# A change to a kernel

A Trainium2 kernel in raw Bass. Each change is traced through the code before it is run; then its result is given, and at the end why.

## The inputs

From the reference program:

~~~python
D_MODEL = 1024
BATCH = 1
SEQ = 256
DEPTH = 2
HEAD_DIM = 64
CHUNK = 64
Q_BLOCK = 128
N_HEADS_A = 8
N_HEADS_B = 8
N_HEADS_C = 8
N_HEADS_D = 8
N_KV_D = 2
LEFT_CHUNKS_C = 8
REL_CLIP = 128
WINDOW_D = 128
WINDOW_CHUNKS_D = WINDOW_D // CHUNK
D_FF = 2816
D_PLE = 256
EPS = 1e-6
NEG = -1e30
A_W = N_HEADS_A * HEAD_DIM
B_W = N_HEADS_B * HEAD_DIM
C_W = N_HEADS_C * HEAD_DIM
D_W = N_HEADS_D * HEAD_DIM
KV_W = N_KV_D * HEAD_DIM
MIX_EVEN = A_W + B_W
MIX_ODD = C_W + D_W
IN_EVEN = 3 * A_W + N_HEADS_A + 3 * B_W
IN_ODD = 3 * C_W + D_W + 2 * KV_W
kernel_name = 'hybrid_streaming_fox_sb_chunk_swa'
_drawn_inputs = setup_inputs
def setup_inputs(seed: int = 0) -> dict:
    key = jax.random.key(seed)
    ks = jax.random.split(key, 24)
    f32 = jnp.float32
    ne = (DEPTH + 1) // 2
    no = DEPTH // 2
    def w(k, shape, fan_in):
        return jax.random.normal(k, shape, f32) * fan_in ** -0.5
    def gain(k, shape):
        return 1.0 + 0.01 * jax.random.normal(k, shape, f32)
    return {
        'x': jax.random.normal(ks[0], (BATCH, SEQ, D_MODEL), f32),
        'p': jax.random.normal(ks[1], (DEPTH, BATCH, SEQ, D_PLE), f32),
        'ln_ffn1': gain(ks[2], (DEPTH, D_MODEL)),
        'w_ffn1_gu': w(ks[3], (DEPTH, D_MODEL, 2 * D_FF), D_MODEL),
        'w_ffn1_down': w(ks[4], (DEPTH, D_FF, D_MODEL), D_FF),
        'ln_mix': gain(ks[5], (DEPTH, D_MODEL)),
        'w_in_even': w(ks[6], (ne, D_MODEL, IN_EVEN), D_MODEL),
        'b_forget': 1.0 + 5.0 * jax.random.uniform(ks[7], (ne, N_HEADS_A), f32),
        'w_out_even': w(ks[8], (ne, MIX_EVEN, D_MODEL), MIX_EVEN),
        'w_in_odd': w(ks[9], (no, D_MODEL, IN_ODD), D_MODEL),
        'rel_bias': 0.1 * jax.random.normal(ks[10], (no, N_HEADS_C, 2 * REL_CLIP + 1), f32),
        'sinks': 0.5 * jax.random.normal(ks[11], (no, N_HEADS_D), f32),
        'w_out_odd': w(ks[12], (no, MIX_ODD, D_MODEL), MIX_ODD),
        'ln_ffn2': gain(ks[13], (DEPTH, D_MODEL)),
        'w_ffn2_gu': w(ks[14], (DEPTH, D_MODEL, 2 * D_FF), D_MODEL),
        'w_ffn2_down': w(ks[15], (DEPTH, D_FF, D_MODEL), D_FF),
        'ln_ple': gain(ks[16], (DEPTH, D_MODEL)),
        'w_ple_gate': w(ks[17], (DEPTH, D_MODEL, D_MODEL), D_MODEL),
        'w_ple_proj': w(ks[18], (DEPTH, D_PLE, D_MODEL), D_PLE),
        'ln_final': gain(ks[19], (D_MODEL,)),
    }
def setup_inputs(seed=0):
    import zlib
    import numpy as np
    out = dict(_drawn_inputs(seed))
    spreads = {}
    factors = {'ln_ffn1': 8.0,
     'ln_mix': 8.0,
     'rel_bias': 31.774,
     'sinks': 7.806,
     'ln_ffn2': 8.0,
     'ln_ple': 64.0,
     'ln_final': 32.215}
    for name, (base, spread) in spreads.items():
        noise = np.random.default_rng([zlib.crc32(name.encode()), seed]).standard_normal(out[name].shape)
        drawn = base * np.exp(spread * noise) if base else spread * noise
        out[name] = __import__('jax').numpy.asarray(drawn.astype(out[name].dtype))
    for name, factor in factors.items():
        out[name] = (out[name] * factor).astype(out[name].dtype)
    return out
~~~

## The kernel

This version passes the check below. Parts that the changes do not touch are left out, as marked.

~~~python
from contextlib import ExitStack
import concourse.bass as bass
from concourse import mybir
ALU = mybir.AluOpType
ACT = mybir.ActivationFunctionType
AX_X = mybir.AxisListType.X
F32 = mybir.dt.float32
F32R = mybir.dt.float32r
BF16 = mybir.dt.bfloat16
I32 = mybir.dt.int32
P = 128
D_MODEL, SEQ, D_FF, D_PLE, DEPTH = 1024, 256, 2816, 256, 2
HD = 64
HEADS = 8
GROUP_W = HEADS * HD
CHUNK = 64
REL_CLIP = 128
KD = D_MODEL // P
KF = D_FF // P
KPLE = D_PLE // P
TOK = SEQ // P
EPS = 1e-6
BIG = 1e30
RING = 4
CH = KD * 256
CH_DOWN = (KF // 2) * P
LOGITS = 3 * P
MAGIC = 0x5F3759DF
NO_SIGN = 0x7FFFFFFF
SCALE = HD ** -0.5
class Phase:
    def __init__(self, kind, layer, which, c0, chunks, units):
        self.kind, self.layer, self.which, self.c0, self.chunks = kind, layer, which, c0, chunks
# ... lines 34 to 36 left out
    for layer in range(DEPTH):
        for kind, which, chunks, unit in (
            ("gu", 0, 2 * KF // 2, CH // 2), ("down", 0, 2 * KD, CH_DOWN // 2),
            ("in", 0, 12 if layer == 0 else 9, CH // 2), ("out", 0, 4, CH // 2),
            ("gu", 1, 2 * KF // 2, CH // 2), ("down", 1, 2 * KD, CH_DOWN // 2),
            ("proj", 0, 1, CH // 2), ("gate", 0, 4, CH // 2),
        ):
# ... lines 44 to 46 left out
def in_tiles(layer):
    tiles = []
    chunk = 0
    for group in range(2):
        neg = not (layer == 0 and group == 1)
        scale = -SCALE if neg else SCALE
# ... lines 53 to 62 left out
        for what in "qkv":
            for j in range(2):
                for n in range(2):
                    if what == "v":
                        tiles.append((chunk, 0, "v", (group, j, n), 1.0))
                    else:
                        tiles.append((chunk, n * P, what, 4 * group + 2 * j + n, scale if what == "q" else 1.0))
                chunk += 1
    return tiles
PLE_TILES = [("p", m) for m in range(KD)] + [("g", m) for m in range(KD)]
# ... lines 73 to 79 stand in the diff
            T += KD
        elif ph.kind == "in":
            tiles = in_tiles(ph.layer)
            ends += [T + sum(t[0] <= r for t in tiles) for r in range(ph.chunks)]
            T += len(tiles)
        elif ph.kind == "out":
            ends += [T + KD + 2 * r + 2 for r in range(ph.chunks)]
            T += 2 * KD
# ... lines 88 to 96 left out
def trunk(nc, x, p, ln_ffn1, w_ffn1_gu, w_ffn1_down, ln_mix, w_in_even, b_forget, w_out_even, w_in_odd,
# ... lines 98 to 101 left out
    for ph in phases:
# ... lines 103 to 109 left out
    with ExitStack() as ctx:
        def sb(name, shape, dt):
            return ctx.enter_context(nc.sbuf_tensor(name, shape, dt))
        def sem(name):
            return ctx.enter_context(nc.semaphore(name))
        xT = sb("xT", [P, KD, SEQ], F32)
        xsA = sb("xsA", [P, KD, 2, SEQ], F32R)
        raw = sb("raw", [P, RING, CH], F32)
        wsp = sb("wsp", [P, RING, 2, CH], F32R)
        with ExitStack() as region:
            osp = region.enter_context(nc.sbuf_tensor("osp", [P, KD, 2, SEQ], F32R))
            qT = region.enter_context(nc.sbuf_tensor("qT", [P, 8, SEQ], F32))
            kT = region.enter_context(nc.sbuf_tensor("kT", [P, 8, SEQ], F32))
            vN = region.enter_context(nc.sbuf_tensor("vN", [P, TOK, 2 * GROUP_W], F32))
        with ExitStack() as region:
            hankel = region.enter_context(nc.sbuf_tensor("hankel", [P, HEADS, 257], F32))
        with ExitStack() as region:
            xin = region.enter_context(nc.sbuf_tensor("xin", [P, TOK, D_MODEL], F32))
            gin = region.enter_context(nc.sbuf_tensor("gin", [P, P], F32))
            proj = region.enter_context(nc.sbuf_tensor("proj", [P, KD, SEQ], F32))
            yT = region.enter_context(nc.sbuf_tensor("yT", [P, KD, SEQ], F32))
            yN = region.enter_context(nc.sbuf_tensor("yN", [P, TOK, D_MODEL], F32))
# ... lines 132 to 135 left out
        with ExitStack() as region:
            pin = region.enter_context(nc.sbuf_tensor("pin", [P, TOK, D_PLE], F32))
            region.enter_context(nc.sbuf_tensor("pin_pad", [P, 6 * 2 * SEQ - TOK * D_PLE], F32))
            psp = region.enter_context(nc.sbuf_tensor("psp", [P, KPLE, 2, SEQ], F32R))
        bias = sb("bias", [P, HEADS, LOGITS], F32)
        probs = sb("probs", [P, 2, LOGITS], F32)
# ... lines 142 to 148 stand in the diff
        ident = sb("ident", [P, P], F32)
        cumtri = sb("cumtri", [P, 2 * P], F32)
        negtri = sb("negtri", [P, P], F32)
        negones = sb("negones", [P, P], F32)
        gains = sb("gains", [P, (4 * DEPTH + 1) * KD], F32)
        gate_n = sb("gate_n", [P, 2, SEQ], F32)
        silu = sb("silu", [P, SEQ], F32)
        hidden = sb("hidden", [P, SEQ], F32)
        tile_s = sb("tile_s", [P, SEQ], F32)
# ... lines 158 to 163 stand in the diff
        nhalf = sb("nhalf", [P, 2], F32)
        rcol = sb("rcol", [P, 2], F32)
        rtmp = sb("rtmp", [P, 2], F32)
        wf_raw = sb("wf_raw", [P, KD, HEADS], F32)
        wf = sb("wf", [P, 2, KD, HEADS], F32R)
        bf = sb("bf", [P, HEADS], F32)
        nsink = sb("nsink", [P, HEADS], F32)
        fl = sb("fl", [P, TOK, HEADS], F32)
# ... lines 172 to 178 left out
        ps = ctx.enter_context(nc.psum_tensor("ps", [P, 8, 512], F32))
        BANK_S, BANK_PT, BANK_F = 4, 6, 7
        BANK_O = (3, 7)
        BANK_COL, BANK_ROW = 7, 6
        landed = [sem(f"landed{s}") for s in range(RING)]
# ... lines 184 to 190 stand in the diff
        gains_t, gains_ready = sem("gains_t"), sem("gains_ready")
        gu_cross, gu_sum, gu_norm = sem("gu_cross"), sem("gu_sum"), sem("gu_norm")
        gu_silu, gu_prod, gu_hi, gu_lo = sem("gu_silu"), sem("gu_prod"), sem("gu_hi"), sem("gu_lo")
        resid, xs_hi, xs_lo = sem("resid"), sem("xs_hi"), sem("xs_lo")
        sq_ready, sq_added = sem("sq_ready"), sem("sq_added")
        col_done, row_done = sem("col_done"), sem("row_done")
        nstep, rcol_ready, rdiag_ready, rstd_ready = sem("nstep"), sem("rcol_ready"), sem("rdiag_ready"), sem("rstd_ready")
        qk_ready, v_ready = sem("qk_ready"), sem("v_ready")
        f_biased = sem("f_biased")
# ... lines 200 to 206 stand in the diff
        exp_done, pt_done, pt_ready = sem("exp_done"), sem("pt_done"), sem("pt_ready")
        sb_abs, sb_e, sb_log, sb_sp, incl_done, sb_a = sem("sb_abs"), sem("sb_e"), sem("sb_log"), sem("sb_sp"), sem("incl_done"), sem("sb_a")
        norm_step, probs_ready, pv_done = sem("norm_step"), sem("probs_ready"), sem("pv_done")
        os_hi, os_lo = sem("os_hi"), sem("os_lo")
# ... lines 211 to 218 stand in the diff
            col = (norm % 4) * DEPTH * KD + (norm // 4) * KD + m if norm < 4 * DEPTH else 4 * DEPTH * KD + m
            return gains[:, col:col + 1]
        def stream(norm):
            return xsB if norm == 4 else xsA
        heads = [(layer, group, h) for layer in range(DEPTH) for group in range(2) for h in range(HEADS)]
# ... lines 224 to 226 left out
        def head_q(g):
            _, group, h = heads[g]
# ... lines 229 to 242 left out
        def in_units(ph, n):
            tiles = IN_TILES[ph.layer]
            ends = n + 1 == len(tiles) or tiles[n + 1][0] > tiles[n][0]
# ... lines 246 to 263 left out
        def weight_source(ph, r):
            i = ph.layer
            if ph.kind == "gu":
                w = (w_ffn1_gu, w_ffn2_gu)[ph.which]
                pair, up = r
                return w[i].rearrange("(k p) n -> p k n", p=P)[:, :, bass.ds(pair * 256 + up * D_FF, 256)]
            if ph.kind == "down":
                w = (w_ffn1_down, w_ffn2_down)[ph.which]
                m, half = r
                return w[i].rearrange("(k p) n -> p k n", p=P)[:, half * (KF // 2):(half + 1) * (KF // 2), bass.ds(m * P, P)]
            if ph.kind == "in":
                w = (w_in_even, w_in_odd)[i]
                if i == 1 and r >= 6:
                    r = (8, 6, 7)[r - 6]
                col = r * 256 + (HEADS if i == 0 and r >= 6 else 0)
                return w[0].rearrange("(k p) n -> p k n", p=P)[:, :, col:col + 256]
            if ph.kind == "out":
                w = (w_out_even, w_out_odd)[i]
                return w[0].rearrange("(k p) n -> p k n", p=P)[:, :, r * 256:(r + 1) * 256]
            if ph.kind == "gate":
                return w_ple_gate[i].rearrange("(k p) n -> p k n", p=P)[:, :, r * 256:(r + 1) * 256]
            return w_ple_proj[i].rearrange("(k p) n -> p k n", p=P)
        block = ctx.enter_context(nc.Block())
        @block.sync
        def _(sp):
            def load(ph, r, c, lap=0):
                if not (isinstance(lap, int) and c < RING):
# ... lines 291 to 304 stand in the diff
                    for r in range(RING):
                        load(ph, (r // 2, r % 2), c0 + r)
                    with sp.Fori(0, (ph.chunks - RING - 2) // RING) as i:
                        for r in range(RING):
                            load(ph, (2 * i + (r + RING) // 2, r % 2), c0 + RING + r, lap=i)
# ... lines 310 to 319 left out
            for half, written in enumerate((y_low, y_high)):
                for t in range(TOK):
                    sp.wait_ge(written, t + 1)
                    sl = slice(512 * half, 512 * (half + 1))
                    sp.dma_start(out_rows[:, t, sl], yN[:, t, sl]).then_inc(stored, 16)
            sp.wait_ge(stored, 2 * 16 * TOK)
        @block.gpsimd
        def _(pool):
            made = [0]
            def const(ins):
                made[0] += 1
                ins.then_inc(consts, 1)
            def settle():
                pool.wait_ge(consts, made[0])
            const(pool.memset(ident[:], 0.0))
            settle()
            diag = dict(compare_op=ALU.not_equal, base=0, pattern=[[-1, P]], channel_multiplier=1)
            const(pool.affine_select(out=ident[:], in_=ident[:], fill=1.0, **diag))
            const(pool.memset(identb[:], 0.0))
            const(pool.memset(cumtri[:], 1.0))
            const(pool.memset(negtri[:], -1.0))
# ... lines 341 to 347 stand in the diff
                                     base=0, pattern=[[1, P]], channel_multiplier=-1))
            const(pool.affine_select(out=negtri[:], in_=negtri[:], fill=0.0, compare_op=ALU.is_ge,
                                     base=0, pattern=[[-1, P]], channel_multiplier=1))
            const(pool.affine_select(out=mask_sb[:], in_=mask_sb[:], fill=-BIG, compare_op=ALU.is_gt,
                                     base=0, pattern=[[1, P]], channel_multiplier=-1))
# ... lines 353 to 360 stand in the diff
                            allow_small_or_imprecise_dtypes=True))
            const(pool.memset(rel_sb[:], 0.0))
            const(pool.memset(sqsum[:], 0.0))
# ... lines 364 to 393 stand in the diff
                if h >= 2:
                    pool.wait_ge(logits_ready, 2 * (soft_no[g - 2] + 1))
                pool.tensor_scalar(bias_swa[:, h % 2], dist_swa[:], 2.0 ** -(h + 1), None, ALU.mult).then_inc(swa_bias, 1)
            for norm in range(6, 9):
                squares(norm)
        @block.scalar
        def _(act):
            ptr = [0]
# ... lines 402 to 409 stand in the diff
                               ACT.Copy).then_inc(hi, 1)
            def phase_of(u):
                return [ph for ph in phases if ph.c0 <= u // 2][-1]
            def advance(to):
                while ptr[0] < min(to, 2 * n_chunks):
                    split_unit(ptr[0], phase_of(ptr[0]))
                    ptr[0] += 1
            state = {"T": 0}
            def hidden_step(F, T, b, f, units):
                act.wait_ge(tile_done, T)
                act.activation(cross[:], ps[:, b:b + 3:2, SEQ:], ACT.Copy).then_inc(gu_cross, 1)
# ... lines 421 to 425 left out
                act.activation(hff[:, f, 0, :], hidden[:], ACT.Copy).then_inc(gu_hi, 1)
            def gate_up(ph):
# ... lines 428 to 448 left out
                state["T"] += 2 * KF
            def next_tile():
                state["T"] += 1
                act.wait_ge(tile_done, state["T"])
            def new_stream(norm, m):
                R = KD * norm + m
# ... lines 455 to 476 stand in the diff
            act.activation(wf[:, 0], wf_raw[:], ACT.Copy).then_inc(wf_hi, 1)
            act.wait_ge(rel_ext, 1)
            act.dma_start(rel_scratch.ap(), rel_sb[:]).then_inc(rel_out, 16)
            advance(2 * RING)
            def down(ph, norm):
                for m in range(KD):
                    state["T"] += 1
                    new_stream(norm, m)
                    if m < KD - 1:
                        advance(2 * (ph.c0 + 2 * m + 6))
            def mixer_in(ph, norm):
                if ph.layer == 1:
                    act.wait_ge(tile_done, state["T"])
                    src = bass.AP(rel_scratch, 0, [[1, P], [3 * P, HEADS], [1, 257]])
                    act.dma_start(hankel[:], src).then_inc(rel_back, 16)
                for n, (chunk, col, what, idx, scale) in enumerate(IN_TILES[ph.layer]):
                    next_tile()
                    if is_v(what):
# ... lines 495 to 500 left out
                        act.activation(vN[:, t, start:start + w], ps[:, in_bank(n), 0:w], ACT.Copy,
                                       scale=rcol[:, t:t + 1]).then_inc(v_ready, 1)
                    if not slots(ph.layer, n):
                        advance(in_units(ph, n))
                    if ph.layer == 1 and (what, idx) == ("vd", 0):
# ... lines 506 to 511 stand in the diff
                        act.activation(fa[:], fa[:], ACT.Exp, scale=-1.0).then_inc(f_act, 1)
                        act.wait_ge(f_act, 1)
                        act.activation(fa[:], fa[:], ACT.Ln, bias=1.0).then_inc(f_act, 1)
                    for i in slots(ph.layer, n):
                        attention_step(ph.layer, i)
                        advance(in_units(ph, n))
            def attention_step(layer, i):
                first, n = 2 * HEADS * layer, 2 * HEADS
                g = first + i
                if i < n:
                    s, b = g % 2, soft_no[g]
                    if not is_sb[g]:
                        for t in range(TOK):
                            act.wait_ge(logits_ready, 2 * b + t + 1)
                            sl = slice(0, P) if t == 0 else slice(P, LOGITS)
                            act.activation(probs[:, s, sl], probs[:, s, sl], ACT.Exp, bias=negmax[:, s, t:t + 1],
                                           scale=-1.0, accum_out=rowsum[:, g % 4, t:t + 1]).then_inc(exp_done, 1)
                        if g >= 3 * HEADS:
                            h = heads[g][2]
                            for t in range(TOK):
                                act.activation(sinkexp[:, g % 4, t:t + 1], nsink[:, h:h + 1], ACT.Exp,
                                               bias=negmax[:, s, t:t + 1], scale=-1.0).then_inc(exp_done, 1)
                    else:
                        k = stick_no[g]
                        act.wait_ge(sb_abs, k + 1)
                        act.activation(probs[:, s], probs[:, s], ACT.Exp, scale=-1.0).then_inc(sb_e, 1)
                        act.wait_ge(sb_e, k + 1)
                        act.activation(probs[:, s], probs[:, s], ACT.Ln, bias=1.0).then_inc(sb_log, 1)
                if 1 <= i <= n and not is_sb[g - 1]:
                    b = soft_no[g - 1]
                    act.wait_ge(pt_done, b + 1)
                    if g - 1 >= 2:
                        act.wait_ge(pv_done, g - 2)
                    act.activation(probsT[:, (g - 1) % 2], ps[:, BANK_PT, 0:LOGITS], ACT.Copy).then_inc(pt_ready, 1)
                if 1 <= i <= n and is_sb[g - 1]:
                    k = stick_no[g - 1]
                    act.wait_ge(incl_done, k + 1)
                    if g - 1 >= 2:
                        act.wait_ge(pv_done, g - 2)
                    act.activation(probsT[:, (g - 1) % 2], ps[:, BANK_S + (g - 1) % 2, 0:LOGITS], ACT.Exp).then_inc(sb_a, 1)
                if 3 <= i and (g - 3) % 2 == 1:
                    pair = (g - 3) // 2
                    act.wait_ge(pv_done, 2 * pair + 2)
                    act.activation(osp[:, pair % KD, 0, :], ps[:, BANK_O[pair % 2], 0:SEQ], ACT.Copy).then_inc(os_hi, 1)
            def mixer_out(ph, norm):
# ... lines 557 to 561 left out
                act.wait_ge(pv_done, 2 * HEADS * (ph.layer + 1))
# ... lines 563 to 604 left out
        def _(dve):
            ptr = [0]
            def split_unit(u, ph, lap=0):
                c, half = u // 2, u % 2
# ... lines 609 to 614 left out
            def advance(to):
                while ptr[0] < min(to, 2 * n_chunks):
                    split_unit(ptr[0], phase_of(ptr[0]))
                    ptr[0] += 1
            state = {"T": 0, "n": 0, "o": 0, "h": 0}
            def hidden_step(F, T, b, f, units):
                dve.wait_ge(tile_done, T)
                dve.wait_ge(gu_cross, F + 1)
                dve.tensor_tensor(cross[:], ps[:, b:b + 3:2, 0:SEQ], cross[:], ALU.add).then_inc(gu_sum, 1)
                dve.wait_ge(gu_sum, F + 1 + GU_START)
                dve.tensor_tensor(gate_n[:], cross[:], rstd[:].unsqueeze(1).broadcast_to([P, 2, SEQ]),
                                  ALU.mult).then_inc(gu_norm, 1)
# ... lines 627 to 629 left out
                dve.tensor_tensor(hidden[:], silu[:], gate_n[:, 1], ALU.mult).then_inc(gu_prod, 1)
# ... lines 631 to 633 left out
                dve.tensor_tensor(hff[:, f, 1, :], hidden[:], hff[:, f, 0, :].bitcast(F32), ALU.subtract).then_inc(gu_lo, 1)
# ... lines 635 to 655 left out
            def next_tile():
                state["T"] += 1
                dve.wait_ge(tile_done, state["T"])
            def low_part(norm, m):
                R = KD * norm + m
                if norm == 8:
                    return
                dve.wait_ge(xs_hi, R + 1)
                xs = stream(norm)
                dve.wait_ge(resid, R + 1)
                dve.scalar_tensor_tensor(xs[:, m, 1, :], xT[:, m], gain(norm, m), xs[:, m, 0, :].bitcast(F32),
                                         ALU.mult, ALU.subtract).then_inc(xs_lo, 1)
            def inverse_root(norm):
                def step(ins):
# ... lines 670 to 677 stand in the diff
                for _ in range(2):
                    step(dve.tensor_tensor(rtmp[:], rcol[:], rcol[:], ALU.mult))
                    step(dve.tensor_tensor(rtmp[:], rtmp[:], nhalf[:], ALU.mult))
                    step(dve.scalar_tensor_tensor(rcol[:], rtmp[:], 1.5, rcol[:], ALU.add, ALU.mult))
                step(dve.tensor_tensor(rtmp[:], rcol[:], rcol[:], ALU.mult))
                step(dve.tensor_tensor(rtmp[:], rtmp[:], nhalf[:], ALU.mult))
                last = dve.scalar_tensor_tensor(rcol[:], rtmp[:], 1.5, rcol[:], ALU.add, ALU.mult)
# ... lines 685 to 688 left out
                for t in range(TOK):
                    dve.tensor_scalar(rdiag[:, t], ident[:], rcol[:, t:t + 1], None, ALU.mult).then_inc(rdiag_ready, 1)
                dve.wait_ge(row_done, norm + 1)
                dve.tensor_scalar(rstd[:], ps[:, BANK_ROW, 0:SEQ], -1.0, None, ALU.mult).then_inc(rstd_ready, 1)
                dve.wait_ge(rstd_ready, norm + 1)
            dve.memset(rtmp[:], 0.0).then_inc(gu_sum, GU_START)
# ... lines 695 to 710 stand in the diff
            dve.tensor_scalar(nsink[:], nsink[:], -1.0, None, ALU.mult).then_inc(f_step, 1)
            dve.wait_ge(wf_hi, 1)
            dve.tensor_tensor(wf[:, 1], wf_raw[:], wf[:, 0].bitcast(F32), ALU.subtract).then_inc(wf_lo, 1)
# ... lines 714 to 719 stand in the diff
                    state["h"] += 1
                    dve.wait_ge(tile_half, state["h"])
                    dve.scalar_tensor_tensor(xT[:, m], ps[:, m % 2, SEQ:], 0.5, tile_s[:], ALU.mult, ALU.add).then_inc(resid, 1)
                    if m < KD - 1:
                        advance(ptr[0] + 1)
                    low_part(norm, m)
                    if m < KD - 1:
                        advance(2 * (ph.c0 + 2 * m + 6))
            def forget_gate():
# ... lines 729 to 740 left out
                dve.scalar_tensor_tensor(logf[:], fl[:], 0.0, fa[:], ALU.min, ALU.subtract).then_inc(f_step, 1)
            def mixer_in(ph, norm):
                for n, (chunk, col, what, idx, scale) in enumerate(IN_TILES[ph.layer]):
# ... lines 744 to 747 left out
                    if not is_v(what):
                        dst = (qT if what == "q" else kT)[:, idx, :]
                        dve.scalar_tensor_tensor(dst, ps[:, bank, 0:SEQ], scale, rstd[:], ALU.mult, ALU.mult).then_inc(qk_ready, 1)
# ... lines 751 to 754 left out
                    if ph.layer == 0 and n == 3:
                        dve.wait_ge(fcum_done, 1)
                        dve.tensor_copy(fcum[:], ps[:, BANK_F, 0:TOK * HEADS].rearrange("p (t h) -> p t h", t=TOK)).then_inc(f_step, 1)
                        dve.wait_ge(f_step, 4)
                    if ph.layer == 0 and 4 <= n < 4 + HEADS:
# ... lines 760 to 762 left out
                        dve.scalar_tensor_tensor(bias[:, h, 0:P], fk[:, 0:P], fcum[:, 0, h:h + 1], mask_causal[:, 0:P],
                                                 ALU.subtract, ALU.add)
                        dve.scalar_tensor_tensor(bias[:, h, P:], fk, fcum[:, 1, h:h + 1], mask_causal[:, P:],
                                                 ALU.subtract, ALU.add).then_inc(bias_ready, 1)
                    for i in slots(ph.layer, n):
                        attention_step(ph.layer, i, in_units(ph, n - 1))
# ... lines 769 to 775 stand in the diff
                    _, group, h = heads[g]
                    dve.wait_ge(scores_done, g + 1)
                    S = ps[:, BANK_S + s, 0:LOGITS]
                    if g >= 2:
                        if is_sb[g - 2]:
# ... lines 781 to 797 left out
                if i < n and not is_sb[g]:
                    def step(ins):
                        state["o"] += 1
                        ins.then_inc(norm_step, 1)
                        dve.wait_ge(norm_step, state["o"])
# ... lines 803 to 812 left out
                if i < n and is_sb[g]:
                    dve.wait_ge(sb_log, stick_no[g] + 1)
                    dve.scalar_tensor_tensor(probs[:, s], S, 0.0, probs[:, s], ALU.max, ALU.add).then_inc(sb_sp, 1)
                if 3 <= i and (g - 3) % 2 == 1:
                    pair = (g - 3) // 2
                    dve.wait_ge(os_hi, pair + 1)
                    dve.tensor_tensor(osp[:, pair % KD, 1, :], ps[:, BANK_O[pair % 2], 0:SEQ], osp[:, pair % KD, 0, :].bitcast(F32),
                                      ALU.subtract).then_inc(os_lo, 1)
            def mixer_out(ph, norm):
                for m in range(KD):
# ... lines 823 to 825 left out
                    dve.tensor_tensor(xT[:, m], ps[:, out_bank(ph.layer, m), 0:SEQ], xT[:, m], ALU.add).then_inc(half_resid, 1)
# ... lines 827 to 879 left out
            for t in range(TOK):
                dve.wait_ge(y_turned, t + 1)
                dve.tensor_scalar(yN[:, t, 0:512], ps[:, 4 + t, :], rcol[:, t:t + 1], None, ALU.mult).then_inc(y_low, 1)
        @block.tensor
        def _(pe):
            reader = {}
            def reuse(bank):
                if bank in reader:
                    pe.wait_ge(*reader[bank])
# ... lines 889 to 902 left out
            def chunk_w(slot, k, col, width=256):
                base = k * width + col
                return wsp[:, slot, 0, base:base + P], wsp[:, slot, 1, base:base + P]
            def tile8(bank, slot, col, xs, xs_base=None, sem_=None, form=product):
                for k in range(KD):
                    ready = (sem_, xs_base + k + 1) if xs_base is not None else None
                    mm = form(bank, chunk_w(slot, k, col), xs[:, k], k == 0, k == KD - 1, ready)
# ... lines 910 to 916 stand in the diff
                    mm = pe.matmul(ps[:, BANK_COL, t:t + 1], sqsum[:, t * P:(t + 1) * P], cumtri[:, 2 * P - 1:2 * P],
                                   start=True, stop=True)
                mm.then_inc(col_done, 1)
            def spread_rows(norm):
                if norm == 2 or norm == 6:
                    pe.wait_ge(pt_ready, soft_no[-1] + 1 if norm == 6 else HEADS)
                for t in range(TOK):
                    pe.wait_ge(rdiag_ready, 2 * norm + t + 1)
                    mm = pe.matmul(ps[:, BANK_ROW, t * P:(t + 1) * P], negones[:], rdiag[:, t], start=True, stop=True)
                mm.then_inc(row_done, 1)
            def chunk_ready(c, lap=0):
                pe.wait_ge(lo, 2 * c + 2 + 2 * RING * lap)
            def gate_up(ph, norm):
                c0, F0 = ph.c0, ph.F0
                xs = stream(norm)
                for r in range(2):
                    chunk_ready(c0 + r)
                    for n in range(2):
                        bank = 2 * r + n
# ... lines 936 to 946 stand in the diff
                    for r in range(RING):
                        c, pair = c0 + 2 + r, 1 + r // 2
                        chunk_ready(c, lap=i)
                        for n in range(2):
# ... lines 951 to 955 left out
            def down(ph, norm):
                half = KF // 2
                R0 = KD * (norm + 1)
                def row_tile(m, lap=0):
                    bank = m % 2
                    for part in range(2):
                        c = ph.c0 + 2 * m + part
                        chunk_ready(c, lap)
                        for k in range(half):
                            f = part * half + k
                            ready = (gu_lo, ph.F0 + f + 1) if m == 0 else None
                            mm = wide_product(bank, chunk_w(c % RING, k, 0, P), hff[:, f], f == 0, f == KF - 1, ready)
                    mm.then_inc(tile_done, 1)
# ... lines 969 to 971 left out
                with pe.Fori(0, KD // 2 - 1) as i:
                    for m in (2, 3):
                        pe.wait_ge(resid, R0 + m - 1 + 2 * i)
# ... lines 975 to 977 left out
            def token_tile(out_, t, xs, weights):
                for k in range(KD):
# ... lines 980 to 983 left out
                    mm = pe.matmul(out_, xlo, w[:, 0], start=False, stop=k == KD - 1)
                return mm
            def forget_logits(xs):
                pe.wait_ge(wf_lo, 1)
                for t in range(TOK):
                    out_ = ps[:, BANK_F, 2 * HEADS * t:2 * HEADS * (t + 1)]
                    for k in range(KD):
                        mm = pe.matmul(out_, xs[:, k, 0, t * P:(t + 1) * P], wf[:, :, k, :], start=k == 0, stop=True,
                                       skip_group_check=k > 0)
                        mm = pe.matmul(out_[:, 0:HEADS], xs[:, k, 1, t * P:(t + 1) * P], wf[:, 0, k, :], start=False,
                                       stop=True, skip_group_check=True)
                mm.then_inc(fl_done, 1)
# ... lines 996 to 1047 left out
            def scores_pair(g):
# ... lines 1049 to 1058 left out
                for t, sl, keys in ((0, slice(0, P), P), (1, slice(P, LOGITS), SEQ)):
                    for e in (g, g + 1):
                        rows, qt = head_q(e)
                        mm = pe.matmul(ps[:, BANK_S + e % 2, sl], qT[rows, qt, t * P:(t + 1) * P], kT[rows, head_k(e), 0:keys],
# ... lines 1063 to 1065 left out
            def middle(g):
                s = g % 2
                if not is_sb[g]:
# ... lines 1069 to 1071 left out
                    for b in range(3):
                        mm = pe.transpose(ps[:, BANK_PT, b * P:(b + 1) * P], probs[:, s, b * P:(b + 1) * P], ident[:])
# ... lines 1074 to 1081 left out
            def values_pair(g):
# ... lines 1083 to 1096 left out
                for e in (g, g + 1):
                    rows = slice(HD * (e % 2), HD * (e % 2 + 1))
                    pe.matmul(ps[rows, BANK_O[pair % 2], 0:SEQ], vN[:, 0, head_v(e):head_v(e) + HD], probsT[:, e % 2, 0:SEQ],
                              start=True, stop=False)
                for e in (g, g + 1):
                    rows = slice(HD * (e % 2), HD * (e % 2 + 1))
# ... lines 1103 to 1127 left out
            def out_half(ph, m, half, norm):
# ... lines 1129 to 1131 left out
                for k in range(KD // 2):
                    f = KD // 2 * half + k
                    ready = (os_lo, KD * ph.layer + f + 1) if m == 0 else None
                    mm = product(bank, chunk_w(c % RING, f, (m % 2) * P), osp[:, f], k == 0, k == KD // 2 - 1, ready)
                mm.then_inc(tile_done, 1)
                reader[bank] = (half_resid, KD * ph.layer + m + 1) if half == 0 else (resid, KD * (norm + 1) + m + 1)
            def mixer_out(ph, norm):
# ... lines 1139 to 1143 left out
                for m in range(KD):
                    out_half(ph, m, 1, norm)
                    if m == 5:
                        pe.wait_ge(in_p, 16 * (ph.layer + 1))
                        for k in range(KPLE):
                            for t in range(TOK):
                                mm = pe.transpose(ps[:, 5, k * SEQ + t * P:k * SEQ + (t + 1) * P], pin[:, t, k * P:(k + 1) * P], ident[:])
                        mm.then_inc(p_t, 1)
            def ple(ph_proj, ph_gate, norm):
                for kind, m in PLE_TILES:
# ... lines 1154 to 1157 left out
                    if kind == "p":
                        if m == 0:
                            pe.wait_ge(p_lo, ph_proj.layer + 1)
                        for k in range(KPLE):
                            mm = product(bank, chunk_w(c % RING, k, m * P, D_MODEL), psp[:, k], k == 0, k == KPLE - 1)
                        mm.then_inc(tile_done, 1)
                    else:
                        tile8(bank, c % RING, (m % 2) * P, stream(norm), KD * norm if m == 0 else None, xs_lo)
                    reader[bank] = (proj_ready if kind == "p" else g_norm, KD * ph_proj.layer + m + 1)
                    if (kind, m) == ("p", 4):
                        column_sums(norm)
# ... lines 1169 to 1185 stand in the diff
                if ph.kind == "gu":
                    gate_up(ph, norm)
                elif ph.kind == "down":
                    down(ph, norm)
                    norm += 1
# ... lines 1191 to 1198 left out
            def result(half):
                for t in range(TOK):
                    bank = (4, 0)[half] + t
                    reuse(bank)
                    for j in range(4):
                        m = 4 * half + j
                        pe.wait_ge(y_ready, m + 1)
                        mm = pe.transpose(ps[:, bank, j * P:(j + 1) * P], yT[:, m, t * P:(t + 1) * P], ident[:])
                    mm.then_inc(y_turned, 1)
# ... lines 1208 to 1228 left out
~~~

## The check

Each version is built for the chip and then run in the instruction-level simulator with its race detector on. The run must end, and the outputs must be finite and agree with the reference within bounds. A version can fail by a data race, a semaphore race, a deadlock, NaN or inf, wrong values, a read of memory that it has not written, or a refusal by the build. The simulator fills memory that was never written with NaN and refuses most reads of bytes that still belong to an earlier tile. The race detector takes semaphore waits and drains, with what follows from them, as order. Queue order serves between TensorE's matmuls and transposes, except in the row-tile case below; on another engine it does not order a compute instruction's write after an earlier compute instruction's read, whatever the distance. It also counts as data races, when nothing orders them, two engines on one PSUM bank and 32-partition quadrant, reads included; two matmuls from different row tiles of one tiling mode into one bank and quadrant; and two Pool instructions in which different Q7 cores both read or both write the same 16 partitions, the cores being counted from each operand's start partition. A wait on an engine's compute instruction covers its earlier compute instructions. Most reads of SBUF or PSUM bytes last written under another tensor's name are refused, padding included.

## Change 1, to the kernel above

~~~diff
--- before.py
+++ after.py
@@ -73,7 +73,7 @@
 def ple_bank(kind, m):
     return m % 4 if kind == "g" else (m + 4) % 6
 def chunk_ends(phases):
-    ends, T = [], KD
+    ends, T = [], 0
     for ph in phases:
         if ph.kind == "down":
             ends += [T + r // 2 + 1 for r in range(ph.chunks)]
@@ -142,7 +142,6 @@
         probsT = sb("probsT", [P, 2, LOGITS], F32)
         bias_swa = sb("bias_swa", [P, 2, LOGITS], F32)
         mask_causal = sb("mask_causal", [P, LOGITS], F32)
-        mask_chunk = sb("mask_chunk", [P, LOGITS], F32)
         dist_swa = sb("dist_swa", [P, LOGITS], F32)
         mask_sb = sb("mask_sb", [P, P], BF16)
         identb = sb("identb", [P, P], BF16)
@@ -158,6 +157,7 @@
         sq = sb("sq", [P, 2, SEQ], F32)
         cross = sq
         sqsum = sb("sqsum", [P, SEQ], F32)
+        ssum = sb("ssum", [P, 2], F32)
         rstd = sb("rstd", [P, SEQ], F32)
         rdiag = sb("rdiag", [P, TOK, P], F32)
         var = sb("var", [P, 2], F32)
@@ -184,7 +184,9 @@
         hi = sem("hi")
         lo = sem("lo")
         tile_done = sem("tile_done")
-        in_x, in_g, in_p, in_small = sem("in_x"), sem("in_g"), sem("in_p"), sem("in_small")
+        in_g, in_p, in_small = sem("in_g"), sem("in_p"), sem("in_small")
+        in_x = [sem(f"in_x{t}") for t in range(TOK)]
+        in_w0, x_turned, sq_nat = sem("in_w0"), sem("x_turned"), sem("sq_nat")
         in_rel, rel_out, rel_back, rel_ext = sem("in_rel"), sem("rel_out"), sem("rel_back"), sem("rel_ext")
         consts = sem("consts")
         dist_abs, dist_done = sem("dist_abs"), sem("dist_done")
@@ -200,7 +202,7 @@
         wf_hi, wf_lo, fl_done, f_step, f_act = sem("wf_hi"), sem("wf_lo"), sem("fl_done"), sem("f_step"), sem("f_act")
         half_resid, tile_half = sem("half_resid"), sem("tile_half")
         fcum_done, fk_done, bias_ready = sem("fcum_done"), sem("fk_done"), sem("bias_ready")
-        chunk_bias = sem("chunk_bias")
+        chunk_bias, chunk_mask = sem("chunk_bias"), sem("chunk_mask")
         swa_bias = sem("swa_bias")
         k_swapped = sem("k_swapped")
         scores_done, logits_ready = sem("scores_done"), sem("logits_ready")
@@ -211,8 +213,9 @@
         p_t, p_hi, p_lo = sem("p_t"), sem("p_hi"), sem("p_lo")
         proj_ready, g_norm, g_sig, g_prod = sem("proj_ready"), sem("g_norm"), sem("g_sig"), sem("g_prod")
         y_ready, y_turned, y_low, y_high, stored = sem("y_ready"), sem("y_turned"), sem("y_low"), sem("y_high"), sem("stored")
-        N_CONSTS, N_IDENT = 21, 2
+        N_CONSTS, N_IDENT = 18, 2
         GU_START = 2
+        WARM = 10
         def gu_bank(f):
             return 4 * (f // 2 % 2) + f % 2
         def gain(norm, m):
@@ -291,14 +294,14 @@
                     sp.wait_ge(lo, 2 * (c - RING) + 2 + 2 * RING * lap)
                 k, n = (KF // 2, P) if ph.kind == "down" else (KPLE, D_MODEL) if ph.kind == "proj" else (KD, 256)
                 dst = raw[:, c % RING, 0:k * n].rearrange("p (k n) -> p k n", k=k)
-                sp.dma_start(dst, weight_source(ph, r)).then_inc(landed[c % RING], 16)
+                if isinstance(lap, int) and c == 0:
+                    sp.dma_start(dst[:, 0:k // 2], weight_source(ph, r)[:, 0:k // 2]).then_inc(in_w0, 16)
+                    sp.dma_start(dst[:, k // 2:], weight_source(ph, r)[:, k // 2:]).then_inc(landed[0], 16)
+                else:
+                    sp.dma_start(dst, weight_source(ph, r)).then_inc(landed[c % RING], 16)
             x_rows = x[0].rearrange("(t p) d -> p t d", p=P)
             for t in range(TOK):
-                sp.dma_start(xin[:, t, :], x_rows[:, t, :]).then_inc(in_x, 16)
-            for n, g in enumerate((ln_ffn1, ln_mix, ln_ffn2, ln_ple)):
-                rows = DEPTH * KD
-                sp.dma_start(gin[n * rows:(n + 1) * rows, :], g.rearrange("l (k p) -> (l k) p", p=P)).then_inc(in_g, 16)
-            sp.dma_start(gin[4 * DEPTH * KD:(4 * DEPTH + 1) * KD, :], ln_final.rearrange("(k p) -> k p", p=P)).then_inc(in_g, 16)
+                sp.dma_start(xin[:, t, :], x_rows[:, t, :]).then_inc(in_x[t], 16)
             for ph in phases:
                 c0 = ph.c0
                 if ph.kind == "gu":
@@ -341,7 +344,6 @@
             const(pool.memset(negones[:], -1.0))
             const(pool.memset(mask_sb[:], 0.0))
             const(pool.memset(mask_causal[:], 0.0))
-            const(pool.memset(mask_chunk[:], 0.0))
             settle()
             const(pool.affine_select(out=identb[:], in_=identb[:], fill=1.0, **diag))
             const(pool.affine_select(out=cumtri[:, 0:P], in_=cumtri[:, 0:P], fill=0.0, compare_op=ALU.is_ge,
@@ -353,8 +355,6 @@
             for col in (0, 2 * P):
                 const(pool.affine_select(out=mask_causal[:, col:col + P], in_=mask_causal[:, col:col + P], fill=BIG,
                                          compare_op=ALU.is_ge, base=0, pattern=[[-1, P]], channel_multiplier=1))
-            for col in (CHUNK, 2 * P + CHUNK):
-                const(pool.memset(mask_chunk[0:CHUNK, col:col + CHUNK], BIG))
             const(pool.iota(dist_swa[:, 0:P], pattern=[[-1, P]], base=0, channel_multiplier=1,
                             allow_small_or_imprecise_dtypes=True))
             const(pool.iota(dist_swa[:, P:], pattern=[[-1, 2 * P]], base=P, channel_multiplier=1,
@@ -364,30 +364,25 @@
             assert made[0] == N_CONSTS, made[0]
             def squares(norm):
                 for m in range(KD):
-                    R = KD * norm + m
+                    R = KD * (norm - 1) + m
                     pool.wait_ge(sq_ready, R + 1)
                     if m == 0:
-                        if norm:
-                            pool.wait_ge(col_done, norm)
+                        if norm > 1:
+                            pool.wait_ge(col_done, norm - 1)
                         pool.tensor_copy(sqsum[:], sq[:, R % 2]).then_inc(sq_added, 1)
                     else:
                         pool.wait_ge(sq_added, R)
                         pool.tensor_tensor(sqsum[:], sqsum[:], sq[:, R % 2], ALU.add).then_inc(sq_added, 1)
             settle()
-            squares(0)
             pool.wait_ge(dist_abs, 1)
-            pool.wait_ge(sq_added, KD)
             for rows, col, n in ((0, CHUNK, CHUNK), (0, P, CHUNK), (0, 2 * P + CHUNK, CHUNK), (CHUNK, P, P)):
                 pool.memset(dist_swa[rows:rows + CHUNK, col:col + n], BIG * 100).then_inc(dist_done, 1)
             pool.wait_ge(dist_done, 4)
             for norm in range(1, 6):
                 squares(norm)
-            pool.wait_ge(rel_back, 16)
-            pool.wait_ge(pv_done, 2 * HEADS)
-            for n, (col, far) in enumerate(((0, P), (P, 2 * P), (2 * P, P))):
-                pool.tensor_tensor(bias[:, :, col:col + P],
-                                   mask_chunk[:, col:col + P].unsqueeze(1).broadcast_to([P, HEADS, P]),
-                                   hankel[:, :, far:far - P:-1], ALU.subtract).then_inc(chunk_bias, 1)
+            pool.wait_ge(chunk_bias, 3)
+            for col in (CHUNK, 2 * P + CHUNK):
+                pool.memset(bias[0:CHUNK, :, col:col + CHUNK], BIG).then_inc(chunk_mask, 1)
             pool.wait_ge(dist_done, 4)
             for h in range(HEADS):
                 g = 3 * HEADS + h
@@ -402,8 +397,11 @@
             def split_unit(u, ph, lap=0):
                 c, half = u // 2, u % 2
                 s, n = c % RING, ph.unit
+                if u == 0 and isinstance(lap, int):
+                    act.wait_ge(in_w0, 16)
+                if half == 0 and not (u == 0 and isinstance(lap, int)) or u == 1 and isinstance(lap, int):
+                    act.wait_ge(landed[s], 16 * (c // RING + 1) + 16 * lap)
                 if half == 0:
-                    act.wait_ge(landed[s], 16 * (c // RING + 1) + 16 * lap)
                     if c >= RING:
                         act.wait_ge(tile_done, tile_end[c - RING] + 2 * RING * lap)
                 act.activation(wsp[:, s, 0, half * n:(half + 1) * n], raw[:, s, half * n:(half + 1) * n],
@@ -455,22 +453,38 @@
                 act.wait_ge(resid, R + 1)
                 if norm < 8:
                     act.activation(stream(norm)[:, m, 0, :], xT[:, m], ACT.Copy, scale=gain(norm, m)).then_inc(xs_hi, 1)
-                if R >= 2:
-                    act.wait_ge(sq_added, R - 1)
+                if R >= KD + 2:
+                    act.wait_ge(sq_added, R - KD - 1)
                 act.activation(sq[:, R % 2], xT[:, m], ACT.Square).then_inc(sq_ready, 1)
                 if norm == 8:
                     act.activation(yT[:, m], xT[:, m], ACT.Copy, scale=gain(norm, m)).then_inc(y_ready, 1)
             nc.scalar.preload_act_table_set("silu_and_others")
+            for n, g in enumerate((ln_ffn1, ln_mix, ln_ffn2, ln_ple)):
+                rows = DEPTH * KD
+                act.dma_start(gin[n * rows:(n + 1) * rows, :], g.rearrange("l (k p) -> (l k) p", p=P)).then_inc(in_g, 16)
+            act.dma_start(gin[4 * DEPTH * KD:(4 * DEPTH + 1) * KD, :], ln_final.rearrange("(k p) -> k p", p=P)).then_inc(in_g, 16)
             act.dma_start(wf_raw[:], w_in_even[0].rearrange("(k p) n -> p k n", p=P)[:, :, 3 * GROUP_W:3 * GROUP_W + HEADS]).then_inc(in_small, 16)
             act.dma_start(bf[:], b_forget.broadcast_to([P, HEADS])).then_inc(in_small, 16)
             act.dma_start(nsink[:], sinks.broadcast_to([P, HEADS])).then_inc(in_small, 16)
-            state["T"] += KD
+            for t in range(TOK):
+                act.wait_ge(in_x[t], 16)
+                act.activation(yN[:, t, :], xin[:, t, :], ACT.Square, accum_out=ssum[:, t:t + 1]).then_inc(sq_nat, 1)
+            def first_copies(b):
+                act.wait_ge(xs_lo, 2 * b + 2)
+                act.activation(xT[:, 2 * b:2 * b + 2, :], ps[:, 2 + b, :].rearrange("p (m t) -> p m t", m=2), ACT.Copy).then_inc(resid, 2)
             act.wait_ge(gains_ready, 1)
-            for m in range(KD):
-                new_stream(0, m)
-                if m in (1, 4):
-                    advance(ptr[0] + 1)
+            for b in range(4):
+                if b == 2:
+                    advance(2)
+                act.wait_ge(x_turned, b + 1)
+                for m in (2 * b, 2 * b + 1):
+                    act.activation(xsA[:, m, 0, :], ps[:, 2 + b, (m % 2) * SEQ:(m % 2 + 1) * SEQ], ACT.Copy,
+                                   scale=gain(0, m)).then_inc(xs_hi, 1)
+            first_copies(0)
+            first_copies(1)
             advance(4)
+            first_copies(2)
+            first_copies(3)
             act.wait_ge(consts, N_CONSTS)
             act.dma_start(rel_sb[:, 0:2 * REL_CLIP + 1], rel_bias[0]).then_inc(in_rel, 16)
             act.wait_ge(in_small, 48)
@@ -506,6 +520,11 @@
                         act.wait_ge(*written(1, n - 1))
                         act.dma_start(kT[0:HD, 5, :], kT[HD:P, 4, :]).then_inc(k_swapped, 16)
                         act.dma_start(kT[HD:P, 5, :], kT[0:HD, 4, :]).then_inc(k_swapped, 16)
+                    if ph.layer == 1 and n == 3:
+                        act.wait_ge(rel_back, 16)
+                        for col, far in ((0, P), (P, 2 * P), (2 * P, P)):
+                            act.activation(bias[:, :, col:col + P], hankel[:, :, far:far - P:-1], ACT.Copy,
+                                           scale=-1.0).then_inc(chunk_bias, 1)
                     if ph.layer == 0 and n == 0:
                         nc.scalar.preload_act_table_set("natural_log_exp_and_others")
                         act.wait_ge(f_step, 2)
@@ -670,8 +689,12 @@
                     state["n"] += 1
                     ins.then_inc(nstep, 1)
                     dve.wait_ge(nstep, state["n"])
-                dve.wait_ge(col_done, norm + 1)
-                step(dve.tensor_scalar(var[:], ps[:, BANK_COL, 0:TOK], 1.0 / D_MODEL, EPS, ALU.mult, ALU.add))
+                if norm:
+                    dve.wait_ge(col_done, norm)
+                else:
+                    dve.wait_ge(sq_nat, TOK)
+                sums = ps[:, BANK_COL, 0:TOK] if norm else ssum[:]
+                step(dve.tensor_scalar(var[:], sums, 1.0 / D_MODEL, EPS, ALU.mult, ALU.add))
                 step(dve.tensor_scalar(rcol[:].bitcast(I32), var[:].bitcast(I32), 1, None, ALU.logical_shift_right))
                 step(dve.tensor_scalar(rcol[:].bitcast(I32), rcol[:].bitcast(I32), -1.0, float(MAGIC), ALU.mult, ALU.add))
                 step(dve.tensor_scalar(nhalf[:], var[:], -0.5, None, ALU.mult))
@@ -695,16 +718,14 @@
             dve.wait_ge(gains_t, 1)
             dve.tensor_copy(gains[:], ps[:, 6, 0:(4 * DEPTH + 1) * KD]).then_inc(gains_ready, 1)
             dve.wait_ge(gains_ready, 1)
-            for m in range(KD):
-                dve.wait_ge(tile_done, m + 1)
-                dve.tensor_copy(xT[:, m], ps[:, m % 4, 0:SEQ]).then_inc(resid, 1)
-                if m:
-                    low_part(0, m - 1)
-                if m in (2, 5):
-                    advance(ptr[0] + 1)
-            low_part(0, KD - 1)
+            for b in range(4):
+                if b == 2:
+                    advance(2)
+                dve.wait_ge(xs_hi, 2 * b + 2)
+                for m in (2 * b, 2 * b + 1):
+                    dve.scalar_tensor_tensor(xsA[:, m, 1, :], ps[:, 2 + b, (m % 2) * SEQ:(m % 2 + 1) * SEQ], gain(0, m),
+                                             xsA[:, m, 0, :].bitcast(F32), ALU.mult, ALU.subtract).then_inc(xs_lo, 1)
             advance(4)
-            state["T"] = KD
             dve.wait_ge(consts, N_CONSTS)
             dve.tensor_scalar(dist_swa[:].bitcast(I32), dist_swa[:].bitcast(I32), NO_SIGN, None, ALU.bitwise_and).then_inc(dist_abs, 1)
             dve.wait_ge(in_small, 48)
@@ -714,6 +735,7 @@
             dve.wait_ge(in_rel, 16)
             dve.tensor_copy(rel_sb[:, 257:], rel_sb[:, 256:257].broadcast_to([HEADS, 3 * P - 257])).then_inc(rel_ext, 1)
             def down(ph, norm):
+                dve.wait_ge(resid, KD)
                 for m in range(KD):
                     next_tile()
                     dve.scalar_tensor_tensor(tile_s[:], ps[:, m % 2, 0:SEQ], 0.5, xT[:, m], ALU.mult, ALU.add).then_inc(tile_half, 1)
@@ -769,7 +791,7 @@
             def attention_step(layer, i, units):
                 first, n = 2 * HEADS * layer, 2 * HEADS
                 if layer == 1 and i == 0:
-                    dve.wait_ge(chunk_bias, 3)
+                    dve.wait_ge(chunk_mask, 2)
                 g = first + i
                 s = g % 2
                 if i < n:
@@ -910,7 +932,7 @@
                 mm.then_inc(tile_done, 1)
                 return mm
             def column_sums(norm):
-                pe.wait_ge(sq_added, KD * (norm + 1))
+                pe.wait_ge(sq_added, KD * norm)
                 if norm in (2, 6):
                     pe.wait_ge(os_lo, KD * (1 + norm // 6))
                 for t in range(TOK):
@@ -936,11 +958,12 @@
                         reuse(bank)
                         tile8(bank, (c0 + r) % RING, n * P, xs, KD * norm if (r, n) == (0, 0) else None, xs_lo,
                               form=wide_product)
-                        if (r, n) == (0, 0):
+                        if (r, n) == (0, 0) and norm:
                             column_sums(norm)
                         if (r, n) == (1, 0):
                             spread_rows(norm)
                 pe.wait_ge(rstd_ready, norm + 1)
+                pe.wait_ge(resid, KD)
                 if ph.which == 1:
                     pe.wait_ge(p_lo, ph.layer + 1)
                 with pe.Fori(0, (ph.chunks - 2) // RING) as i:
@@ -1169,17 +1192,20 @@
                     if (kind, m) == ("g", 0):
                         spread_rows(norm)
             pe.wait_ge(consts, N_IDENT)
+            for _ in range(WARM):
+                pe.matmul(ps[:, 0, 0:P], ident[:], ident[:], start=True, stop=True)
             pe.wait_ge(in_g, 16 * 5)
             G = (4 * DEPTH + 1) * KD
             pe.transpose(ps[:, 6, 0:G], gin[0:G, :], ident[0:G, 0:G]).then_inc(gains_t, 1)
-            pe.wait_ge(in_x, 16 * TOK)
-            for m in range(KD):
-                if m >= 4:
-                    pe.wait_ge(resid, m - 3)
-                for t in range(TOK):
-                    mm = pe.transpose(ps[:, m % 4, t * P:(t + 1) * P], xin[:, t, m * P:(m + 1) * P], ident[:])
-                mm.then_inc(tile_done, 1)
-                reader[m % 4] = (resid, m + 1)
+            for t in range(TOK):
+                pe.wait_ge(in_x[t], 16)
+                for m in range(KD):
+                    col = (m % 2) * SEQ + t * P
+                    mm = pe.transpose(ps[:, 2 + m // 2, col:col + P], xin[:, t, m * P:(m + 1) * P], ident[:])
+                    if t == TOK - 1 and m % 2 == 1:
+                        mm.then_inc(x_turned, 1)
+            for b in range(4):
+                reader[2 + b] = (resid, 2 * b + 2)
             pe.wait_ge(consts, N_CONSTS)
             norm = 0
             for n, ph in enumerate(phases):
~~~

### Trace

1. Hunks in order.
- `chunk_ends` starts T at 0.
- `mask_chunk` goes; `ssum` [P,2] arrives.
- Semaphores: `in_x` becomes a list; `in_w0`, `x_turned`, `sq_nat`, `chunk_mask` are new.
- `N_CONSTS` 21→18, `WARM` added.
- sync: chunk 0 loads in two halves, x per-tile semaphore, gain loads leave.
- Pool: mask memsets go, `squares` shifts by one norm, bias building becomes two memsets.
- scalar: split waits, shifted `sq_added`, gain DMAs, natural-layout squares into `yN`, x taken from banks 2–5, `first_copies`, bias from `hankel` at layer 1 n==3.
- vector: `inverse_root(0)` from `ssum`, low parts from PSUM, `resid` wait in `down`, `chunk_mask` wait.
- tensor: `column_sums` shift, skip at norm 0, `resid` wait, warm matmuls, transposes into banks 2–5.

2. tile_done base. The startup transposes no longer increment `tile_done`. Does every counter follow? `chunk_ends` begins at 0; scalar drops `state["T"] += KD`; vector drops `state["T"] = KD` and keeps the initial 0. The first gate-up tile gives 1 on all sides. Consistent in the printed lines.

3. consts. Removed are one memset of `mask_chunk` and two more in its loop: three, and 21−3=18 agrees with the Pool assert. `N_IDENT` 2 still covers ident's memset and select, which is all the ten warm matmuls read. They write bank 0, which nobody reads before the gate-up tile starts it again, on the same engine.

4. Chunk 0. k=8, so the halves are k 0–3 and 4–7, 1024 elements each, equal to `unit` = CH//2. Unit 0 waits `in_w0` 16; unit 1 waits `landed[0]` 16. Unit 8 (c=4) waits `landed[0]` 32: one half-load plus one full load gives 32. For other slots half 0 still waits, since `not (u == 0 ...)` is true. The load of c=4 waits lo ≥ 2, thus after both halves were consumed. Each in-flight DMA has its own semaphore count; closed.

5. x path, PSUM. Tensor writes t=0 for m 0..7 into banks 2+m//2, then t=1; `x_turned` rises at m=1,3,5,7 of t=1. Scalar at b=0 waits 1 and reads bank 2 while tensor may write bank 3: separate banks. Vector at b=0 waits `xs_hi` 2, so scalar has finished both reads of bank 2. `first_copies(0)` waits `xs_lo` 2, so vector has finished. Last trip b=3: `xs_hi` 8, `xs_lo` 8, bank 5. No two engines share a bank in time. Columns (m%2)*256 + t*128 match the rearrange to [m, t]; all 512 are written.

6. Cycle between scalar and vector? Scalar does hi for b=0,1, units 0,1, hi for b=2,3, copies 0,1 (need `xs_lo` 4), units 2,3, copies 2,3. Vector does lo for b=0,1, units 0,1 (behind scalar's hi increments), lo for b=2,3, units 2,3. Every wait points to earlier work on the other queue; no cycle.

7. Bank reuse by gate-up. r=0 uses banks 0,1; r=1 uses 2,3, with reader (resid,2) and (resid,4). The loop reaches banks 4–7 only after `rstd_ready` and the added `pe.wait_ge(resid, KD)`, which covers copies 2 and 3. Bank 6 held gains; `spread_rows(0)` waits `rdiag_ready`, later on vector than the gains copy. Closed.

8. `resid` now has two incrementing engines. Scalar adds 2 four times, reaching 8; vector's first increment is in `down`, behind `dve.wait_ge(resid, KD)`. Waits up to 8 are met only by scalar, above 8 only by vector after the wait. An increment of 2 is already used by `GU_START`. That same wait orders vector's read of `xT` after scalar's write.

9. Does `yN` as scratch collide? From the region bytes: xin 0–8K, gin to 8.5K, proj to 16.5K, yT to 24.5K, yN to 32.5K. Overlapping tensors are written later: `hidden_step` writes hff (its allocation is left out), with vector past `sq_nat` 2 in `inverse_root(0)`, and scalar behind vector's products made after it. Nothing reads `yN` until the result phase rewrites it. Reads of xin by scalar are covered by `sq_nat`, by tensor through `tile_done`.

10. Norm 0 statistic. `ssum[:, t]` has token t*128+p on partition p, the layout of the matmul with the ones column. accum_out is written fresh, as `rowsum` slots g%4 are reused without a clear. `inverse_root(0)` waits `sq_nat` 2; SBUF operand and fp32 are legal on VectorE.

11. Shifted counts. new_stream at norm 1, m=0: R=8, parity 0, `sq_ready` reaches 1; Pool R=0 waits 1, sq[:,0]. R=10 waits `sq_added` 1; norm 8 m=7, R=71, waits 62, Pool finally at 64. `column_sums(norm)` waits 8·norm; `col_done` reaches norm; Pool at norm 2 waits 1. `sq` aliases `cross`: R=8 no longer waits on Pool, but `resid` 9 comes from vector after all its gate-up reads of cross. Closed.

12. Pool without `squares(0)`: the `dist_swa` memsets wait `dist_abs`, and vector issued it after 18 consts; `sqsum` was settled. The memset at start partition 64 changes core mapping against the iota, but that wait covers it.

13. Chunk bias. Scalar reads hankel 128..1, 256..129, 128..1, the same slices as before, after `rel_back` 16. Old readers of bias in layer 0: scalar itself waited `pv_done` 16 in `mixer_out`, replacing Pool's wait. Pool waits `chunk_bias` 3, writes 1e30 into rows 0–63; 1e30 minus a hankel value rounds to the same number. Vector waits `chunk_mask` 2 and through it scalar's writes. hankel overlays osp: scalar's osp write follows `logits_ready`, behind that chain.

14. Could vector need `chunk_mask` before scalar reaches n=3? Heads of group 0 need a k tile, and q fills n=0..3, so the first slot is n≥4; `slots` itself is left out. In the n=3 trip the copies also precede the slot loop. Pool reaches its wait after `squares(5)`, whose inputs precede mixer_in. No cycle.

15. Space shrinks by 1.5 KiB. Gain DMAs move to the scalar queue; tensor waits the full 80. Forecast: a pass is likely. The riskiest access is tensor's overwriting of banks 2–5 while scalar and vector still read them, closed by the reader entries and `pe.wait_ge(resid, KD)`. What remains is only unseen lines.

Verdict before the run: it passes the check (chance of passing: 88 in 100).

### Result

The version passed the check.

## Why change 1 passed

A near version failed with a semaphore race:

~~~text
SemaphoreRace: Activation (I-830) waits for semaphore $107 in_x >= 16, which can be met by SP (I-52) (incremented it to 16) and also by SP (I-53) (incremented it to 32): on hardware the wait may pass after either.
~~~

From that version to this one:

~~~diff
--- before.py
+++ after.py
@@ -185,5 +185,6 @@
         lo = sem("lo")
         tile_done = sem("tile_done")
-        in_x, in_g, in_p, in_small = sem("in_x"), sem("in_g"), sem("in_p"), sem("in_small")
+        in_g, in_p, in_small = sem("in_g"), sem("in_p"), sem("in_small")
+        in_x = [sem(f"in_x{t}") for t in range(TOK)]
         in_w0, x_turned, sq_nat = sem("in_w0"), sem("x_turned"), sem("sq_nat")
         in_rel, rel_out, rel_back, rel_ext = sem("in_rel"), sem("rel_out"), sem("rel_back"), sem("rel_ext")
@@ -301,5 +302,5 @@
             x_rows = x[0].rearrange("(t p) d -> p t d", p=P)
             for t in range(TOK):
-                sp.dma_start(xin[:, t, :], x_rows[:, t, :]).then_inc(in_x, 16)
+                sp.dma_start(xin[:, t, :], x_rows[:, t, :]).then_inc(in_x[t], 16)
             for ph in phases:
                 c0 = ph.c0
@@ -467,5 +468,5 @@
             act.dma_start(nsink[:], sinks.broadcast_to([P, HEADS])).then_inc(in_small, 16)
             for t in range(TOK):
-                act.wait_ge(in_x, 16 * (t + 1))
+                act.wait_ge(in_x[t], 16)
                 act.activation(yN[:, t, :], xin[:, t, :], ACT.Square, accum_out=ssum[:, t:t + 1]).then_inc(sq_nat, 1)
             def first_copies(b):
@@ -1198,5 +1199,5 @@
             pe.transpose(ps[:, 6, 0:G], gin[0:G, :], ident[0:G, 0:G]).then_inc(gains_t, 1)
             for t in range(TOK):
-                pe.wait_ge(in_x, 16 * (t + 1))
+                pe.wait_ge(in_x[t], 16)
                 for m in range(KD):
                     col = (m % 2) * SEQ + t * P
~~~

The place most easily broken is the partial wait on the x loads. The two `sp.dma_start(xin[:, t, :], ...)` copies are in flight together, and scalar now starts squaring tile 0 before tile 1 has landed. With one semaphore, `act.wait_ge(in_x, 16)` asks for the first DMA's full count while the second adds to the same count. That is the near version's message: Activation's wait for `in_x >= 16` "can be met by SP (I-52)" and "also by SP (I-53)". The Trainium skill's DMA page gives the reason: a DMA posts its 16 increments from engines that finish independently, so two DMAs in flight on one semaphore can fill the count before the first has landed.

The line that keeps it right is `in_x = [sem(f"in_x{t}") for t in range(TOK)]`, with `.then_inc(in_x[t], 16)` and `wait_ge(in_x[t], 16)` on scalar and tensor: each semaphore has a single incrementer. The old kernel's only printed wait, `pe.wait_ge(in_x, 16 * TOK)`, needed both DMAs in full, so one semaphore was enough there.

The split chunk 0 follows the same rule: `in_w0` for one half, `landed[0]` for the other.

The rule comes from the message and a skill page. What the race would do on a chip was not run.

The trace in hindsight. Step 4 holds the deciding rule for DMAs that are waited on separately, "Each in-flight DMA has its own semaphore count", but applies it to chunk 0; for the x loads only step 1 notes "x per-tile semaphore", and no step tests that wait, the one the near version broke. Step 15's riskiest access, banks 2–5, is a different place.
Step 6 has one false phrase: vector's "units 0,1 (behind scalar's hi increments), lo for b=2,3" is right, but "Every wait points to earlier work on the other queue" omits scalar's waits on DMA and tensor (`in_w0`, `landed`, `x_turned`); these also form no printed cycle.
Steps 9, 13 and 14 lean on left-out lines (`hff`'s allocation, the logits code, `slots`). The pass settles those for the simulator.

To carry over. When a change makes an engine wait for the first of several DMAs in flight rather than for all of them, check that each DMA waited on separately increments its own semaphore.
